# A change to a kernel

A Trainium2 kernel in raw Bass. Each change is traced through the code before it is run; then its result is given, and at the end why.

## The inputs

From the reference program:

~~~python
D_MODEL = 1024
BATCH = 1
SEQ = 512
DEPTH = 1
GRID_W = 64
CTX_LEN = 256
N_Q_HEADS = 8
N_KV_HEADS = 2
HEAD_DIM = 64
GROUP = N_Q_HEADS // N_KV_HEADS
ATTN_DIM = N_Q_HEADS * HEAD_DIM
KV_DIM = N_KV_HEADS * HEAD_DIM
CONV_DIM = D_MODEL - ATTN_DIM
MIX_DIM = ATTN_DIM + CONV_DIM
CONV_K = 3
OFF_K = ATTN_DIM
OFF_V = OFF_K + KV_DIM
OFF_B = OFF_V + KV_DIM
OFF_C = OFF_B + CONV_DIM
OFF_U = OFF_C + CONV_DIM
MIX_IN_DIM = OFF_U + CONV_DIM
D_FF = 2816
N_MOD = 9
ROPE_THETA = 10000.0
Q_BLOCK = 128
ATTN_SCALE = HEAD_DIM ** -0.5
EPS = 1e-6
CHUNK = 64
N_META = 16
DN_HEADS = 8
DN_DK = 128
DN_DV = 256
DN_CONV = 4
DN_QK = DN_HEADS * DN_DK
DN_V = DN_HEADS * DN_DV
SB_HEADS = 8
SB_DH = 128
SB_W = SB_HEADS * SB_DH
SB_BLOCK = 128
D_FF_2 = -(-8 * D_MODEL // (3 * 256)) * 256
PROJ_WIDTH = 2 * DN_QK + 2 * DN_V + 2 * DN_HEADS + 3 * SB_W + 2 * D_MODEL
RMS_EPS = 1e-6
L2_EPS = 1e-6
_drawn_inputs = setup_inputs
def setup_inputs(seed=0):
    out = dict(first_inputs(seed))
    for name, value in second_inputs(seed + 1).items():
        if name != "x":
            out[name + "_2"] = value
    return out
def setup_inputs(seed=0):
    import zlib
    import numpy as np
    out = dict(_drawn_inputs(seed))
    spreads = {}
    factors = {'norm_ffn1': 5.793,
     'q_norm': 8.0,
     'k_norm': 8.0,
     'attn_out_norm': 4.316,
     'conv_out_norm': 4.358,
     'norm_ffn2': 6.478,
     'norm_mix_gain_2': 4.062,
     'dn_out_norm_gain_2': 8.0,
     'sb_q_norm_gain_2': 27.492,
     'sb_k_norm_gain_2': 26.957,
     'norm_ffn_gain_2': 12.953}
    for name, (base, spread) in spreads.items():
        noise = np.random.default_rng([zlib.crc32(name.encode()), seed]).standard_normal(out[name].shape)
        drawn = base * np.exp(spread * noise) if base else spread * noise
        out[name] = __import__('jax').numpy.asarray(drawn.astype(out[name].dtype))
    for name, factor in factors.items():
        out[name] = (out[name] * factor).astype(out[name].dtype)
    return out
~~~

## The kernel

This version passes the check below. Parts that the changes do not touch are left out, as marked.

~~~python
from contextlib import ExitStack
import concourse.bass as bass
from concourse import mybir
BASE = 16512
TOP = 229344
P = 128
F32 = mybir.dt.float32
F32R = mybir.dt.float32r
ALU = mybir.AluOpType
ACT = mybir.ActivationFunctionType
AX = mybir.AxisListType
D = 1024
KT = 8
TX = 512
TC = 256
T1 = TX + TC
T2 = 528
NH = 8
FF = 22
# ... lines 20 to 44 left out
SIZES = [P] * 4 + [16]
# ... lines 46 to 71 left out
def delta_order():
    first = products("w_proj", [1 + j for j in range(4)] + [7 + j for j in range(4)] + [5, 6])
# ... lines 74 to 160 left out
DELTA = delta_order()
# ... lines 162 to 170 stand in the diff
    def ada(j):
        plan.extend(("w_ada", 8 * j + i, 8, False) for i in range(8))
# ... lines 173 to 205 left out
    for n, (name, i, nt, parts) in enumerate(plan):
# ... lines 207 to 217 left out
PLAN = unit_plan()
RAW, PARTS = 3, 4
UNIT = {u[:2]: n for n, u in enumerate(PLAN)}
SPLITS = [n for n, u in enumerate(PLAN) if u[3]]
SPLIT = {n: m for m, n in enumerate(SPLITS)}
ADA = {n: a for a, n in enumerate(n for n, u in enumerate(PLAN) if not u[3] and u[1] // 8 not in (2, 3, 4))}
# ... lines 224 to 229 stand in the diff
           (split_of("w_proj", 1), split_of("w_o2", 0))]
LOW = ["pool" if any(a <= m < b for a, b in _POOLED) else "dve" for m in range(len(SPLITS))]
# ... lines 232 to 234 left out
        self.order, self.last, self.held, self.of = list(banks), {}, {}, {}
    def use(self, name, sem, value, keep=False):
        bank = self.order.pop(0)
        self.of[name] = (bank, self.last.get(bank))
        self.last[bank] = (sem, value)
        if keep:
            self.held[name] = bank
        else:
            self.order.append(bank)
# ... lines 244 to 247 left out
class Line:
# ... lines 249 to 252 left out
        self.before = None
        self.table = None
    def wait_ge(self, sem, value):
        if value > self.met.get(sem.name, 0):
            self.met[sem.name] = value
            self.e.wait_ge(sem, value)
    def own(self):
        if self.before is not None:
            self.wait_ge(*self.before)
    def then_inc(self, instruction, sem):
        instruction.then_inc(sem, 1)
        self.sent[sem.name] = self.sent.get(sem.name, 0) + 1
        self.before = (sem, self.sent[sem.name])
# ... lines 266 to 273 left out
    def copy(self, out, in_, sem):
        self.act(out, in_, ACT.Copy, sem)
    def tt(self, out, a, b, op, sem):
        self.own()
        self.then_inc(self.e.tensor_tensor(out, a, b, op), sem)
    def ts(self, out, a, s1, s2, op0, op1, sem):
        self.own()
        if s2 is None:
            self.then_inc(self.e.tensor_scalar(out, a, s1, None, op0), sem)
        else:
            self.then_inc(self.e.tensor_scalar(out, a, s1, s2, op0, op1), sem)
    def stt(self, out, a, s, b, op0, op1, sem):
        self.own()
        self.then_inc(self.e.scalar_tensor_tensor(out=out, in0=a, scalar=s, in1=b, op0=op0, op1=op1), sem)
# ... lines 288 to 290 left out
class Signals:
# ... lines 292 to 310 stand in the diff
        self.q_raw, self.q_sq, self.q_mm, self.q_ln, self.q_v, self.q_exp = (
            new("q_raw"), new("q_sq"), new("q_mm"), new("q_ln"), new("q_v"), new("q_exp"))
# ... lines 313 to 317 left out
        self.conv_in, self.conv_u, self.conv = new("conv_in"), new("conv_u"), new("conv")
        self.dg_dve, self.dg_act, self.gate_turn, self.gate_col = (
# ... lines 320 to 327 stand in the diff
            new("p_pair"), new("p_u"), new("p_turn"), new("p_ut"), new("p_level"))
        self.p_x, self.p_xc, self.p_um, self.p_us = new("p_x"), new("p_xc"), new("p_um"), new("p_us")
        self.p_vt, self.p_vs, self.p_qg, self.p_kg = new("p_vt"), new("p_vs"), new("p_qg"), new("p_kg")
        self.s_k, self.s_r, self.s_v, self.s_vc, self.s_d, self.s_o, self.s_s, self.s_oc = (
            new("s_k"), new("s_r"), new("s_v"), new("s_vc"), new("s_d"), new("s_o"), new("s_s"), new("s_oc"))
        self.n_sq, self.n_mm, self.n_ln, self.n_v, self.n_exp, self.n_step, self.n_z, self.n_hi, self.n_lo = (
# ... lines 334 to 342 stand in the diff
        self.pv, self.oc, self.oc_hi, self.oc_lo, self.sb_branch = (
            new("pv"), new("oc"), new("oc_hi"), new("oc_lo"), new("sb_branch"))
        self.sig, self.gated = new("sig"), new("gated")
        self.mix_add, self.final, self.o2_add = new("mix_add"), new("final"), new("o2_add")
class Mem:
    def __init__(self, nc, at):
        self.nc, self.at = nc, at
    def put(self, name, shape, dt=F32):
        n = 4
        for d in shape[1:]:
            n *= d
        t = self.nc.alloc_sbuf_tensor_at(name, shape, dt, offset=self.at)
        self.at += (n + 31) // 32 * 32
        assert self.at <= TOP, (name, self.at - TOP)
        return t
class Tiles:
    def __init__(self, nc):
        mem = Mem(nc, BASE)
        self.small = mem.put("small", [P, NSMALL])
        self.const = mem.put("const", [P, NCONST])
        self.raw = [mem.put(f"w_raw{i}", [P, 8, P]) for i in range(RAW)]
        self.hi = [mem.put(f"w_hi{i}", [P, 8, P], F32R) for i in range(PARTS)]
        self.lo = [mem.put(f"w_lo{i}", [P, 8, P], F32R) for i in range(PARTS)]
        self.M = mem.put("M", [P, 9, KT, 2])
        self.AM = mem.put("AM", [P, 3, KT, 2])
        self.GM = mem.put("GM", [P, 2, KT, 2])
# ... lines 369 to 371 left out
        high = low + 2 * 4 * TX * 4 + 512
        mem = Mem(nc, high)
        self.xh = mem.put("x1h", [P, KT, T1], F32R)
        self.xl = mem.put("x1l", [P, KT, T1], F32R)
        after_xn = mem.at
        self.X = mem.put("X", [P, KT, T1])
# ... lines 378 to 383 stand in the diff
        self.row = mem.put("row", [2, 2, 512])
        t = Mem(nc, low)
# ... lines 386 to 388 left out
        self.const1 = mem.put("const1", [P, NCONST1])
# ... lines 390 to 432 left out
        self.S = mem.put("S", [P, 2 * P])
# ... lines 434 to 441 left out
        mem.at = self.fs_at
# ... lines 443 to 456 left out
    def c1(self, name):
        a, n = CONST1[name]
        return self.const1[:, a:a + n]
ADD_AT, ADD_PER = [0, 48, 72], [2, 1, 1]
SQUARES = {0: 0, 1: 1, 4: 2, 5: 3, 7: 4}
DIRECT = {2: 0, 3: 4, 6: 8}
MOD_AT, MOD_PER = {0: 0, 1: 16, 2: 32, 3: 40, 4: 48, 6: 56}, {0: 2, 1: 2, 2: 1, 3: 1, 4: 1, 6: 1}
DMM = {2: 0, 3: 3, 6: 6}
US = [0, 3, 6, 9, 11, 13, 14]
XC = [0, 2, 4, 6, 7, 8, 9]
# ... lines 467 to 473 stand in the diff
RAW_AT = {u: n + 1 for n, u in enumerate(ev[2] for ev in DELTA + STICK
# ... lines 475 to 479 left out
class Banks:
    def __init__(self, s):
# ... lines 482 to 489 stand in the diff
        r.use(("ada", 5, 1), s.ada_row, 12)
        r.use(("adaturn", 5), s.ada_m, 6)
# ... lines 492 to 556 left out
    def ada(self, r, s, j):
        r.use(("ada", j, 0), s.ada_row, 2 * j + 1)
        r.use(("ada", j, 1), s.ada_row, 2 * j + 2)
        r.use(("adaturn", j), s.ada_m, j + 1)
# ... lines 561 to 674 left out
def tensor(e, s, t, B, ps):
    w = Line(e)
    cs = t.cs
    def bank_of(name):
        bank, before = B.of[name]
        if before is not None:
            w.wait_ge(*before)
# ... lines 682 to 684 left out
    def quantum(name, i, k, xh, xl, cols, ready=None, first=0):
        m = split_of(name, i)
        nt = PLAN[SPLITS[m]][2]
        hi, lo = t.hi[m % PARTS], t.lo[m % PARTS]
        if k == 0:
            w.wait_ge(s.high, m + 1)
            low_of(m)
        out = pair(ps, bank_of(("p", m)))
        kk = (k + first) % nt
        if ready is not None:
            w.wait_ge(ready[0], ready[2] + kk + 1)
            w.wait_ge(ready[1], ready[2] + kk + 1)
        for j, (c0, n) in enumerate(cols):
            for p, (a, x) in enumerate(((hi, xh), (hi, xl), (lo, xh))):
                ins = e.matmul(out[:, 512 * j:512 * j + n], a[:, kk, :], x[:, kk, c0:c0 + n],
                               start=k == 0 and p == 0, stop=k == nt - 1 and p == 2)
        if k == nt - 1:
            w.then_inc(ins, s.product)
    def product(name, i, xh, xl, cols, ready=None, first=0):
        for k in range(PLAN[UNIT[name, i]][2]):
            quantum(name, i, k, xh, xl, cols, ready, first)
    def ada_units(j, u):
        bank = pair(ps, bank_of(("ada", j, u)))
# ... lines 708 to 715 stand in the diff
            w.then_inc(ins, s.ada)
    def ada_sum(j, u):
# ... lines 718 to 721 left out
            ins = e.matmul(bank[0:2, 0:512], t.pick[:, 2 * v:2 * v + 2], t.ada_acc[:, u, v, :], start=v == 0, stop=v == 1)
        w.then_inc(ins, s.ada_sum)
    def ada_turn(j):
        bank = pair(ps, bank_of(("adaturn", j)))
        w.wait_ge(s.ada_row, 2 * j + 2)
        for i in range(8):
            ins = e.transpose(bank[:, 2 * i:2 * i + 2], t.row[:, i // 4, (i % 4) * P:(i % 4 + 1) * P],
                              cs("ident", 2, 2))
        w.then_inc(ins, s.ada_turn)
    def ada(j):
        ada_units(j, 0)
        ada_units(j, 1)
        ada_turn(j)
    def total(occ, acc, cols):
        out = pair(ps, bank_of(("sum", occ)))
        w.wait_ge(s.const, 16)
        w.wait_ge(s.square_sum, 7 * SQUARES[occ] + 7)
        for j, (c0, n) in enumerate(cols):
            ins = e.matmul(out[:, 512 * j:512 * j + n], cs("ones"), acc[:, c0:c0 + n], start=True, stop=True)
        w.then_inc(ins, s.sum_mm)
    def total_direct(occ, sq, tiles, cols):
# ... lines 743 to 749 left out
    def ffn(n, xh, xl, hh, hl, cols, occ):
# ... lines 751 to 759 stand in the diff
                    ada_turn(ADA_TURNS[f])
                if n == 1 and f == 0:
                    ada_turn(8)
# ... lines 763 to 770 stand in the diff
    ada_units(5, 1)
    ada_turn(5)
    ada_units(6, 0)
    ada_units(6, 1)
    for ev in QKV:
# ... lines 776 to 781 left out
        elif ev[0] == "ones":
            i = ev[1]
            out = pair(ps, bank_of(ev))
            w.wait_ge(s.const1, 16)
# ... lines 786 to 804 left out
    for ev in ATTENTION:
# ... lines 806 to 834 left out
        elif ev[0] == "mm":
            m = split_of("w_mix_in", ev[2])
            if ev[3] == 0:
                w.wait_ge(s.high, m + 1)
# ... lines 839 to 841 left out
            hi, lo = t.hi[m % PARTS], t.lo[m % PARTS]
            for p, (a, x) in enumerate(((hi, t.xh), (hi, t.xl), (lo, t.xh))):
                ins = e.matmul(out, a[:, k, :], x[:, k, 0:TX], start=k == 0 and p == 0, stop=k == KT - 1 and p == 2)
            if k == KT - 1:
                w.then_inc(ins, s.product)
# ... lines 847 to 853 left out
    for k in range(KT):
        m = split_of("w_mix_out", k)
        if k == 0:
            w.wait_ge(s.high, m + 1)
            low_of(m)
            for kk in (4, 5, 6, 7, 0, 1, 2, 3):
                at = 16 + (kk - 4 if kk >= 4 else kk + 4) + 1
                w.wait_ge(s.mod_hi, at)
                w.wait_ge(s.mod_lo, at)
                out = pair(ps, bank_of(("p", m)))
                hi, lo = t.hi[m % PARTS], t.lo[m % PARTS]
# ... lines 865 to 888 left out
        for i, (r, (c0, n)) in enumerate(((0, COLS2[0]), (0, COLS2[1]), (32, COLS2[0]), (32, COLS2[1]))):
# ... lines 890 to 896 left out
        for c0, n, C in WIDE:
# ... lines 898 to 904 left out
    def turn(h):
        UT = t.UT[h % 2]
        for i, (c0, n, C) in enumerate(WIDE):
# ... lines 908 to 914 left out
        for i, (c0, n, C) in enumerate(WIDE[:XC[lv] - XC[lv - 1]]):
# ... lines 916 to 928 left out
        c0, n, C = WIDE[0 if i in (0, 1, 3) else 1]
# ... lines 930 to 937 left out
        for i, (c0, n, C) in enumerate(WIDE[:XC[lv] - XC[lv - 1]]):
# ... lines 939 to 991 left out
        for i, (c0, n) in enumerate(COLS2):
# ... lines 993 to 996 left out
    def l2(h, i, ev):
        w.wait_ge(s.l2_sq, 2 * h + i + 1)
        for j, (c0, n) in enumerate(COLS2):
            bank = ps[:, bank_of((*ev, j)), :]
            w.then_inc(e.matmul(bank[:, 0:n], cs("ones"), t.r[0][:, c0:c0 + n], start=True, stop=True), s.l2_mm)
    def branch(h, k):
# ... lines 1003 to 1009 left out
        hi, lo = t.hi[m % PARTS], t.lo[m % PARTS]
        for j, (c0, n) in enumerate(COLS2):
# ... lines 1012 to 1050 left out
    def head_norm(h, i, ev):
        w.wait_ge(s.k_sq, 2 * h + i + 1)
        for j, (c0, n) in enumerate(COLS2):
            bank = ps[:, bank_of((*ev, j)), :]
            w.then_inc(e.matmul(bank[:, 0:n], cs("ones"), t.sr[2][:, c0:c0 + n], start=True, stop=True), s.k_mm)
    def scores(h, jb):
        n = SIZES[jb]
        w.wait_ge(s.k_norm, 3 * h + 3)
        for i, (c0, wd) in enumerate(SPANS[jb]):
# ... lines 1060 to 1062 left out
    def stick_values(h):
        w.wait_ge(s.k_raw, RAW_AT[49 + 3 * h + 2])
        for i, (c0, n, C) in enumerate(WIDE):
# ... lines 1066 to 1074 left out
        for i, (c0, wd) in enumerate(SPANS[jb]):
# ... lines 1076 to 1086 left out
        for i, (c0, wd) in enumerate(COLS2):
# ... lines 1088 to 1094 left out
    def stick_branch(h, k):
        m = split_of("w_bsb", h)
        if k == 0:
            w.wait_ge(s.high, m + 1)
# ... lines 1099 to 1102 left out
        hi, lo = t.hi[m % PARTS], t.lo[m % PARTS]
        for j, (c0, n) in enumerate(COLS2):
            for p, (a, b) in enumerate(((hi, t.sbh), (hi, t.sbl), (lo, t.sbh))):
                ins = e.matmul(out[:, 512 * j:512 * j + n], a[:, k, :], b[:, 0, c0:c0 + n], start=p == 0, stop=p == 2)
        w.then_inc(ins, s.product)
# ... lines 1108 to 1131 left out
def scalar(e, s, t, B, ps, ins, x_spill, h_spill):
# ... lines 1133 to 1135 left out
    def highs(m, last):
        while split[0] <= min(m + PARTS, last):
            n = split[0]
# ... lines 1139 to 1148 stand in the diff
        else:
            w.wait_ge(s.ada, ADA[UNIT["w_ada", 8 * j + 4 * u + 3]] + 1)
        w.wait_ge(s.ada_turn, j)
        w.copy(t.row[:, u, :], pair(ps, B.of["ada", j, u][0])[0:2, 0:512], s.ada_row)
    def ada_rows(j):
        ada_row(j, 0)
        ada_row(j, 1)
    def square(occ, k, src, acc, sq):
        if k >= 3:
            w.wait_ge(s.square_sum, 7 * SQUARES[occ] + k - 2)
        w.act(acc if k == 0 else sq[k % 2], src, ACT.Square, s.square)
    def square_direct(occ, k, src, sq):
        if k >= 2:
            w.wait_ge(s.dmm, DMM[occ] + k - 1)
# ... lines 1163 to 1171 left out
        w.act(y, tt, ACT.Exp, s.root_exp, scale=-0.5)
    def mod_hi(occ, k, hi, z):
        w.wait_ge(s.mod_ab, MOD_AT[occ] + MOD_PER[occ] * (k + 1))
        w.copy(hi[:, k, :], z[k % 4], s.mod_hi)
    def ffn(n, hh, sl, hf, cols, src, occ, acc, sq, last):
        for p, (f0, nf) in enumerate(FF_PARTS):
            def hidden(f):
                w.wait_ge(s.ff_mul, FF * n + f + 1)
                w.copy(hh[:, f - f0, :], hf[f % 2], s.ff_hi)
            for f in range(f0, f0 + nf):
# ... lines 1182 to 1187 left out
                w.wait_ge(s.product, DONE[m])
                w.wait_ge(s.ff_mul, max(FF * n + f - 1, 0))
                w.act(as_halves(sl[f % 2], cols), halves(pair(ps, B.of["p", m][0]), cols), ACT.Silu, s.ff_silu)
                highs(m, last)
            for k in range(KT):
# ... lines 1193 to 1196 left out
                if p == 2 and occ is not None and k > 0:
                    w.wait_ge(s.ff_add, added(n, p, k - 1))
                    square(occ, k - 1, src[:, k - 1, :], acc, sq)
        if occ is not None:
# ... lines 1201 to 1222 stand in the diff
    e.dma_start(x_spill, t.X[:, :, 0:TX]).then_inc(s.x_out, 16)
    ada_row(5, 0)
# ... lines 1225 to 1232 left out
    w.wait_ge(s.product, end_of("w_out1_2", KT - 1))
    w.wait_ge(s.x_out, 16)
    w.wait_ge(s.mod_ab, 32)
    e.dma_start(t.const1[:], ins["const1"]).then_inc(s.const1, 16)
    last = split_of("w_mix_in", 18)
    for ev in QKV + [("mm", None, 7, 0)]:
        if ev[0] == "mm" and ev[3] == 0:
            i = ev[2]
            if 0 < i < 7:
# ... lines 1242 to 1245 left out
                w.wait_ge(s.product, DONE[m])
# ... lines 1247 to 1252 left out
        elif ev[0] == "ones":
            i = ev[1]
            T = TX if i < 4 else T1
# ... lines 1256 to 1259 left out
        elif ev[0] == "vturn":
            m = split_of("w_mix_in", 6)
            w.wait_ge(s.product, DONE[m])
# ... lines 1263 to 1279 left out
    def conv_in(j):
        i, which = divmod(j, 3)
        m = split_of("w_mix_in", 7 + j)
        w.wait_ge(s.product, DONE[m])
# ... lines 1284 to 1303 left out
    w.wait_ge(s.product, end_of("w_mix_in", 18))
# ... lines 1305 to 1313 left out
    for occ, src in ((2, t.mixc), (3, t.att)):
# ... lines 1315 to 1321 left out
    last = split_of("w_mix_out", KT - 1)
# ... lines 1323 to 1339 left out
    last = split_of("w_out2_2", KT - 1)
# ... lines 1341 to 1351 left out
    last = split_of("w_proj", 88)
# ... lines 1353 to 1388 left out
        for c0, n, C in WIDE:
            w.act(t.DT[0:n, c0:c0 + C, 0:n], t.DT[0:n, c0:c0 + C, 0:n], ACT.Exp, s.p_exp)
        for c0, n, C in WIDE:
            w.act(t.ekd[0:n, c0:c0 + C], t.ekd[0:n, c0:c0 + C], ACT.Exp, s.p_exp)
        w.act(t.gB[:], t.gB[:], ACT.Exp, s.p_exp)
    def turn(h):
        for i, (c0, n, C) in enumerate(WIDE):
# ... lines 1396 to 1398 left out
        for i, (c0, n, C) in enumerate(WIDE[:XC[lv] - XC[lv - 1]]):
# ... lines 1400 to 1420 left out
        for i, (c0, n) in enumerate(COLS2):
# ... lines 1422 to 1441 left out
    def l2(h, i, ev):
        w.wait_ge(s.l2, 2 * h + i)
        for j, (c0, n) in enumerate(COLS2):
# ... lines 1445 to 1463 left out
        if ended is not None and ev[0] in ("mm", "branch", "silu"):
# ... lines 1465 to 1506 left out
    w.wait_ge(s.product, PRODUCT["w_bdn", 2 * NH - 1, 3])
    w.wait_ge(s.n_lo, 2 * NH)
    w.wait_ge(s.branch, KT * NH)
    def square_head(h, i):
        w.wait_ge(s.k_mm, 4 * h + 2 * i)
        w.act(t.sr[2][:], t.Fs[h % 2][:, i, :], ACT.Square, s.k_sq)
    def head_norm(h, i, ev):
        w.wait_ge(s.k_norm, 3 * h + 2 * i)
        for j, (c0, n) in enumerate(COLS2):
            w.wait_ge(s.k_mm, 4 * h + 2 * i + j + 1)
# ... lines 1517 to 1521 left out
        for i, (c0, wd) in enumerate(SPANS[jb]):
# ... lines 1523 to 1531 left out
        for i, (c0, n, C) in enumerate(WIDE):
# ... lines 1533 to 1539 left out
    def weighed(h):
        for i, (c0, n) in enumerate(COLS2):
# ... lines 1542 to 1544 left out
        if h > 0:
            w.wait_ge(s.product, PRODUCT["w_bsb", h - 1, KT - 1])
# ... lines 1547 to 1549 left out
        if ended is not None and ev[0] in ("mm", "branch", "qsq", "ksq"):
# ... lines 1551 to 1580 left out
    last = len(SPLITS) - 1
    w.wait_ge(s.product, end_of("w_proj", 88))
# ... lines 1583 to 1593 left out
def vector(e, s, t, B, ps):
    w = Line(e)
    sm, cs = t.sm, t.cs
    split = [0, 0]
# ... lines 1598 to 1607 stand in the diff
                acc = t.ada_acc[:, u, c, :]
                if k == 0:
# ... lines 1610 to 1612 left out
    def lows(m, last):
        while split[0] <= min(m + PARTS, last):
            n = split[0]
            split[0] += 1
            for at in range(split[1], SPLITS[n]):
                if at in ADA_V:
                    ada_weigh(*divmod(PLAN[at][1], 8))
            split[1] = SPLITS[n]
# ... lines 1621 to 1627 stand in the diff
        ap = pair(ps, B.of["adaturn", j][0])
        w.wait_ge(s.ada_turn, j + 1)
# ... lines 1630 to 1636 stand in the diff
    def root(occ, v, tt, y):
# ... lines 1638 to 1641 left out
    def mod_lo(occ, k, lo, hi, z):
        w.wait_ge(s.mod_hi, KT * occ + k + 1)
        w.tt(lo[:, k, :], z, hi[:, k, :].bitcast(F32), ALU.subtract, s.mod_lo)
    def modulate(occ, x, y, groups, i, j, hi, lo, z, beside=None):
        for k in range(KT):
            zk = z[k % 4]
            if k >= 4:
                w.wait_ge(s.mod_hi, KT * occ + k - 3)
# ... lines 1650 to 1656 stand in the diff
            if k:
                mod_lo(occ, k - 1, lo, hi, z[(k - 1) % 4])
            if beside is not None and k == 6:
                beside()
        mod_lo(occ, KT - 1, lo, hi, z[(KT - 1) % 4])
    def gained(occ, x, y, gain, hi, lo, z):
        for k in range(KT):
            if k >= 4:
                w.wait_ge(s.mod_hi, KT * occ + k - 3)
# ... lines 1666 to 1669 left out
    def ffn(n, x, hh, hl, sl, hf, cols, groups, gate, last):
        def gated_product(f, m):
            w.wait_ge(s.product, DONE[m])
            w.wait_ge(s.ff_silu, FF * n + f + 1)
            if f >= 2:
                w.wait_ge(s.ff_hi, FF * n + f - 1)
            w.tt(as_halves(hf[f % 2], cols), as_halves(sl[f % 2], cols), halves(pair(ps, B.of["p", m][0]), cols),
                 ALU.mult, s.ff_mul)
        def hidden(f, f0):
            w.wait_ge(s.ff_hi, FF * n + f + 1)
            w.tt(hl[:, f - f0, :], hf[f % 2], hh[:, f - f0, :].bitcast(F32), ALU.subtract, s.ff_lo)
        def add(k, m):
            w.wait_ge(s.product, DONE[m])
# ... lines 1683 to 1690 left out
        for p, (f0, nf) in enumerate(FF_PARTS):
            for f in range(f0, f0 + nf):
# ... lines 1693 to 1700 left out
                if n == 0:
                    if f - 1 in ADA_TURNS:
# ... lines 1703 to 1712 stand in the diff
                    gated_product(f0 + nf - 1, m - 1)
# ... lines 1714 to 1720 left out
        add(KT - 1, split_of(f"w_out{n + 1}_2", KT - 1))
# ... lines 1722 to 1734 stand in the diff
    root_v(1, D, f[2], COLS1)
# ... lines 1736 to 1739 left out
    w.wait_ge(s.product, end_of("w_out1_2", KT - 1))
    w.wait_ge(s.mod_hi, 2 * KT)
    ada(6)
    w.wait_ge(s.const1, 16)
    for ev in QKV:
        if ev[0] == "ones":
            i = ev[1]
            T = TX if i < 4 else T1
            raw, v, tt, y = (a[:, 0:T] for a in t.qk[i % 2][0:4])
# ... lines 1749 to 1755 left out
        elif ev[0] == "rot":
            i = ev[1]
            raw, v, tt, y = (a[:] for a in t.qk[i % 2][0:4])
# ... lines 1759 to 1774 left out
    def largest(n):
# ... lines 1776 to 1778 left out
        w.then_inc(e.reduce_max(x[:, 0:1], pair(ps, B.of["score", n][0])[:, 0:T1], AX.X), s.softmax)
# ... lines 1780 to 1786 left out
    def convolved(i):
        m = split_of("w_mix_in", 9 + 3 * i)
        w.wait_ge(s.product, DONE[m])
# ... lines 1790 to 1811 left out
    w.wait_ge(s.product, end_of("w_mix_in", 18))
# ... lines 1813 to 1819 left out
    last = split_of("w_mix_out", KT - 1)
# ... lines 1821 to 1853 left out
    last = split_of("w_out2_2", KT - 1)
# ... lines 1855 to 1863 left out
    last = split_of("w_proj", 88)
# ... lines 1865 to 1891 left out
        for c0, n, C in WIDE:
# ... lines 1893 to 1909 left out
        for c0, n, C in WIDE:
# ... lines 1911 to 1917 left out
        for c0, n, C in WIDE:
# ... lines 1919 to 1923 left out
        for i, (c0, n, C) in enumerate(WIDE):
# ... lines 1925 to 1936 left out
        c0, n, C = WIDE[0 if i in (0, 1, 3) else 1]
# ... lines 1938 to 1948 left out
        for i, (c0, n, C) in enumerate(WIDE[:XC[lv] - XC[lv - 1]]):
# ... lines 1950 to 1977 left out
        for i, (c0, n) in enumerate(COLS2):
# ... lines 1979 to 1990 left out
    def l2(h, i, ev):
        y = t.r[5][:]
        for j, (c0, n) in enumerate(COLS2):
# ... lines 1994 to 2002 stand in the diff
        u = split_of("w_bdn", 2 * h + k // 4)
        w.wait_ge(s.product, PRODUCT["w_bdn", 2 * h + k // 4, k % 4])
# ... lines 2005 to 2011 left out
    w.wait_ge(s.mod_hi, 5 * KT)
# ... lines 2013 to 2057 left out
    def head_norm(h, i, ev):
        v, tt, y = t.sr[5][:], t.sr[0][:], t.sr[1][:]
        for j, (c0, n) in enumerate(COLS2):
# ... lines 2061 to 2069 stand in the diff
            w.ts(dst, dst, float(P) ** -0.5, None, ALU.mult, None, s.k_norm)
    def softplus(h, jb):
        n, lo = SIZES[jb], jb * P
# ... lines 2073 to 2077 left out
    def less(h, jb):
        n, lo = SIZES[jb], jb * P
        for i, (c0, wd) in enumerate(SPANS[jb]):
# ... lines 2081 to 2085 left out
    def strict(h, jb):
        n, lo = SIZES[jb], jb * P
# ... lines 2088 to 2090 left out
    def stick_branch(h, k):
        w.wait_ge(s.product, PRODUCT["w_bsb", h, k])
# ... lines 2093 to 2132 left out
    w.wait_ge(s.product, end_of("w_proj", 88))
    last = len(SPLITS) - 1
# ... lines 2135 to 2137 left out
    for k in range(KT):
        m = split_of("w_o2", k)
        lows(m - 1, last)
        w.wait_ge(s.product, DONE[m])
# ... lines 2142 to 2147 left out
def gpsimd(e, s, t, B):
# ... lines 2149 to 2151 left out
    def lows(m, last):
        while split[0] <= min(m + PARTS, last):
            n = split[0]
# ... lines 2155 to 2161 stand in the diff
            w.wait_ge(s.square, KT * SQUARES[occ] + k + 1)
            w.tt(acc, acc, sq[k % 2], ALU.add, s.square_sum)
    def modulate(occ, root, x, y, z):
        w.wait_ge(s.root, 3 * (root + 1))
        for k in (2, 5):
            if k >= 4:
                w.wait_ge(s.mod_hi, KT * occ + k - 3)
                w.wait_ge(s.mod_lo, KT * occ + k - 3)
            w.tt(z[k % 4], x[:, k, :], y, ALU.mult, s.mod_pool)
    w.memset(t.pick[:], 0.0, s.pick)
# ... lines 2172 to 2179 stand in the diff
    w.wait_ge(s.x_out, 16)
    w.wait_ge(s.mod_lo, 2 * KT)
    w.wait_ge(s.mod_hi, 2 * KT)
    w.memset(t.cu[:], 0.0, s.zeros)
    w.memset(t.vp[:], 0.0, s.zeros)
    last = split_of("w_mix_in", 18)
    w.wait_ge(s.const1, 16)
# ... lines 2187 to 2201 left out
    w.wait_ge(s.mod_lo, 5 * KT)
    w.wait_ge(s.mod_hi, 5 * KT)
    w.memset(t.craw[:], 0.0, s.zeros)
    w.memset(t.gbt[:], 0.0, s.zeros)
    last = split_of("w_proj", 88)
    lows(split_of("w_proj", 0), last)
    def decay(h):
        for i, (c0, n, C) in enumerate(WIDE):
# ... lines 2210 to 2213 left out
        for i, (c0, n, C) in enumerate(WIDE[:XC[lv] - XC[lv - 1]]):
# ... lines 2215 to 2223 left out
        if ended is not None and ev[0] in ("mm", "branch", "silu"):
# ... lines 2225 to 2254 left out
        if ended is not None and ev[0] in ("mm", "branch"):
# ... lines 2256 to 2261 left out
    sums(7, t.f2[5][:], [t.f2[2][:], t.f2[3][:]])
# ... lines 2263 to 2269 stand in the diff
                w.wait_ge(s.low_pool if LOW[m] == "pool" else s.low_dve, LOW_COUNT[m])
            elif before in ADA:
# ... lines 2272 to 2278 stand in the diff
def program(nc, ins, out):
# ... lines 2280 to 2298 left out
    def put(name, a, at=0):
        c[:, CONST[name][0] + at:CONST[name][0] + at + a.shape[1]] = a
# ... lines 2301 to 2338 left out
    def put(name, v, rows=P):
        s, n = SMALL[name]
        sm[0:rows, s:s + n] = v
# ... lines 2342 to 2395 left out
    ins = {n: nc.dram_tensor("in_" + n, v.shape, F32, kind="ExternalInput").ap() for n, v in a.items()}
# ... lines 2397 to 2401 left out
~~~

## The check

Each version is built for the chip and then run in the instruction-level simulator with its race detector on. The run must end, and the outputs must be finite and agree with the reference within bounds. A version can fail by a data race, a semaphore race, a deadlock, NaN or inf, wrong values, a read of memory that it has not written, or a refusal by the build. The simulator fills memory that was never written with NaN and refuses most reads of bytes that still belong to an earlier tile.

## Change 1, to the kernel above

~~~diff
--- before.py
+++ after.py
@@ -162,9 +162,9 @@
 STICK = stick_order()
 QKV = qkv_order()
 ATTENTION = attention_order()
-ADA_UNITS = {f: [(2, 2 * f), (2, 2 * f + 1)] for f in range(4)}
+ADA_UNITS = {1: [(2, 0), (2, 1), (2, 2)], 2: [(2, 3), (2, 4), (2, 5)], 3: [(2, 6), (2, 7)]}
 ADA_UNITS.update({f: [(3 + (f - 4) // 8, (f - 4) % 8)] for f in range(4, 20)})
-ADA_SUMS = {2: (2, 0), 4: (2, 1), 8: (3, 0), 12: (3, 1), 16: (4, 0), 20: (4, 1)}
+ADA_SUMS = {3: (2, 0), 4: (2, 1), 8: (3, 0), 12: (3, 1), 16: (4, 0), 20: (4, 1)}
 ADA_TURNS = {5: 2, 13: 3, 21: 4}
 def unit_plan():
     plan = []
@@ -224,6 +224,10 @@
 ADA_V = {n: a for a, n in enumerate(n for n, u in enumerate(PLAN) if not u[3] and u[1] // 8 in (2, 3, 4))}
 PRODUCT = {u: n + 1 for n, u in enumerate(finish_order(PLAN))}
 DONE = [PRODUCT[(*PLAN[n][:2], {"w_bdn": 3, "w_bsb": 7}.get(PLAN[n][0], 0))] for n in SPLITS]
+EARLY = {n: divmod(n - RAW, 3) for n in range(RAW, RAW + 12)}
+def ring(n):
+    r = n if n < RAW else n - len(EARLY)
+    return r % RAW, r // RAW + 1
 def split_of(name, i):
     return SPLIT[UNIT[name, i]]
 _POOLED = [(split_of("w_mix_in", 0), split_of("w_mix_out", 0)),
@@ -292,19 +296,21 @@
     def __init__(self, nc, ctx):
         def new(name):
             return ctx.enter_context(nc.semaphore(name))
-        self.small, self.const, self.x, self.const1 = new("small"), new("const"), new("x"), new("const1")
+        self.small, self.const, self.const1 = new("small"), new("const"), new("const1")
+        self.x = [new("x_first"), new("x_second")]
         self.x_out, self.x_back, self.meta = new("x_out"), new("x_back"), new("meta")
         self.h_out, self.h_back, self.out = new("h_out"), new("h_back"), new("out")
         self.raw = [new(f"raw{i}") for i in range(RAW)]
+        self.early = [new(f"early{i}") for i in range(len(EARLY) // 3)]
         self.high, self.low_dve, self.low_pool = new("high"), new("low_dve"), new("low_pool")
         self.product, self.ada = new("product"), new("ada")
         self.ada_v, self.ada_sum, self.pick = new("ada_v"), new("ada_sum"), new("pick")
         self.silu_c, self.ada_row, self.ada_turn, self.ada_m = new("silu_c"), new("ada_row"), new("ada_turn"), new("ada_m")
-        self.gains = new("gains")
+        self.step = new("step")
         self.square, self.square_sum, self.sum_mm = new("square"), new("square_sum"), new("sum_mm")
         self.dsq, self.dmm = new("dsq"), new("dmm")
         self.root_ln, self.root_v, self.root_exp, self.root = new("root_ln"), new("root_v"), new("root_exp"), new("root")
-        self.mod_dve, self.mod_pool, self.mod_ab = new("mod_dve"), new("mod_pool"), new("mod_ab")
+        self.mod_pool, self.mod_ab = new("mod_pool"), new("mod_ab")
         self.mod_hi, self.mod_lo = new("mod_hi"), new("mod_lo")
         self.ff_silu, self.ff_mul, self.ff_hi, self.ff_lo, self.ff_add = (
             new("ff_silu"), new("ff_mul"), new("ff_hi"), new("ff_lo"), new("ff_add"))
@@ -320,8 +326,8 @@
             new("dg_dve"), new("dg_act"), new("gate_turn"), new("gate_col"))
         self.d_raw, self.d_tap, self.d_silu, self.z_raw, self.z_silu = (
             new("d_raw"), new("d_tap"), new("d_silu"), new("z_raw"), new("z_silu"))
-        self.l2_sq, self.l2_mm, self.l2_ln, self.l2_v, self.l2_exp, self.l2_step, self.l2 = (
-            new("l2_sq"), new("l2_mm"), new("l2_ln"), new("l2_v"), new("l2_exp"), new("l2_step"), new("l2"))
+        self.l2_sq, self.l2_mm, self.l2_ln, self.l2_v, self.l2_exp, self.l2 = (
+            new("l2_sq"), new("l2_mm"), new("l2_ln"), new("l2_v"), new("l2_exp"), new("l2"))
         self.p_bc, self.p_gb, self.p_dt, self.p_exp, self.p_incl, self.p_gl, self.p_lt = (
             new("p_bc"), new("p_gb"), new("p_dt"), new("p_exp"), new("p_incl"), new("p_gl"), new("p_lt"))
         self.p_pair, self.p_u, self.p_turn, self.p_ut, self.p_level = (
@@ -334,9 +340,8 @@
             new("n_sq"), new("n_mm"), new("n_ln"), new("n_v"), new("n_exp"), new("n_step"), new("n_z"),
             new("n_hi"), new("n_lo"))
         self.branch = new("branch")
-        self.k_raw, self.k_sq, self.k_mm, self.k_ln, self.k_v, self.k_exp, self.k_step, self.k_norm = (
-            new("k_raw"), new("k_sq"), new("k_mm"), new("k_ln"), new("k_v"), new("k_exp"), new("k_step"),
-            new("k_norm"))
+        self.k_raw, self.k_sq, self.k_mm, self.k_ln, self.k_v, self.k_exp, self.k_norm = (
+            new("k_raw"), new("k_sq"), new("k_mm"), new("k_ln"), new("k_v"), new("k_exp"), new("k_norm"))
         self.z_mm, self.z_copy, self.z_abs, self.z_ln, self.z_sp, self.vt_mm, self.vt = (
             new("z_mm"), new("z_copy"), new("z_abs"), new("z_ln"), new("z_sp"), new("vt_mm"), new("vt"))
         self.w_mm, self.w_sub, self.w_exp, self.w_out = new("w_mm"), new("w_sub"), new("w_exp"), new("w_out")
@@ -378,6 +383,8 @@
         self.h1h = mem.put("h1h", [P, 8, T1], F32R)
         self.h1l = mem.put("h1l", [P, 8, T1], F32R)
         t = Mem(nc, low)
+        self.early = Mem(nc, after_xn + 4 * KT * T1).put("w_early", [P, len(EARLY), 2, 512])
+        self.z1 = Mem(nc, after_xn - 4 * KT * T1).put("z1", [P, KT, T1])
         self.f1 = [(t if i < 5 else mem).put(f"f1_t{i}", [P, T1]) for i in range(6)]
         self.ada_acc = mem.put("ada_acc", [P, 2, 2, 512])
         mem.at = max(mem.at, TOP - 4224)
@@ -467,7 +474,7 @@
 SPANS = [[(0, 264), (264, 264)]] + [[(jb * P, T2 - jb * P)] for jb in range(1, 5)]
 SPAN_AT = [0, 2, 3, 4, 5, 6]
 W_AT = {4: 0, 3: 1, 2: 2, 1: 3, 0: 4}
-POOLED = {0: 0, 1: 2, 3: 4}
+POOLED = {1: 0, 3: 2}
 SUB_AT = {4: 0, 3: 2, 2: 4, 1: 6, 0: 8}
 def added(n, p, k):
     return ADD_AT[n] + ADD_PER[n] * (KT * p + k + 1)
@@ -482,8 +489,10 @@
         self.of = {}
         r = Ring([0, 1, 2, 3])
         self.ada(r, s, 0)
+        r.use(("ada", 1, 0), s.ada_row, 3)
         r.use(("sum", 0), s.root_v, 1)
-        self.ada(r, s, 1)
+        r.use(("ada", 1, 1), s.ada_row, 4)
+        r.use(("adaturn", 1), s.ada_m, 2)
         self.ffn(r, s, 0)
         r.use(("ada", 5, 0), s.ada_row, 11)
         r.use(("sum", 1), s.root_v, 2)
@@ -708,8 +717,13 @@
         w.wait_ge(s.silu_c, 1)
         for v in range(4):
             n = UNIT["w_ada", 8 * j + 4 * u + v]
-            w.wait_ge(s.raw[n % RAW], 16 * (n // RAW + 1))
-            a = t.raw[n % RAW][:].rearrange("p a b -> p (a b)").rearrange("p (a b) -> p a b", a=2)
+            if n in EARLY:
+                w.wait_ge(s.early[EARLY[n][0]], 16)
+                a = t.early[:, n - RAW, :, :]
+            else:
+                slot, turn = ring(n)
+                w.wait_ge(s.raw[slot], 16 * turn)
+                a = t.raw[slot][:].rearrange("p a b -> p (a b)").rearrange("p (a b) -> p a b", a=2)
             for i in range(2):
                 k = 2 * v + i
                 ins = e.matmul(bank[0:2, 0:512], t.sc[:, 2 * k:2 * k + 2], a[:, i, :], start=k == 0, stop=k == KT - 1)
@@ -751,9 +765,13 @@
         name = f"w_in{n + 1}"
         for p, (f0, nf) in enumerate(FF_PARTS):
             for f in range(f0, f0 + nf):
-                ready = (s.mod_hi, s.mod_lo, KT * occ) if f == 0 else None
-                product(name, f, xh, xl, cols, ready)
-                product(name, FF + f, xh, xl, cols)
+                if f == 0:
+                    for k in range(KT):
+                        quantum(name, f, k, xh, xl, cols, (s.mod_hi, s.mod_lo, KT * occ))
+                        quantum(name, FF + f, k, xh, xl, cols)
+                else:
+                    product(name, f, xh, xl, cols)
+                    product(name, FF + f, xh, xl, cols)
                 if n == 0 and f in ADA_SUMS:
                     ada_sum(*ADA_SUMS[f])
                 if n == 0 and f in ADA_TURNS:
@@ -763,8 +781,10 @@
             for k in range(KT):
                 product(f"w_out{n + 1}_{p}", k, hh, hl, cols, (s.ff_hi, s.ff_lo, FF * n + f0) if k == 0 else None)
     ada(0)
+    ada_units(1, 0)
     total(0, t.f1[5], COLS1)
-    ada(1)
+    ada_units(1, 1)
+    ada_turn(1)
     ffn(0, t.xh, t.xl, t.h1h, t.h1l, COLS1, 0)
     ada_units(5, 0)
     total(1, t.f1[5], COLS1)
@@ -1139,10 +1159,11 @@
             split[0] += 1
             at = SPLITS[n]
             nt = PLAN[at][2]
-            w.wait_ge(s.raw[at % RAW], 16 * (at // RAW + 1))
+            slot, filled = ring(at)
+            w.wait_ge(s.raw[slot], 16 * filled)
             if n >= PARTS:
                 w.wait_ge(s.product, DONE[n - PARTS])
-            w.copy(t.hi[n % PARTS][:, 0:nt, :], t.raw[at % RAW][:, 0:nt, :], s.high)
+            w.copy(t.hi[n % PARTS][:, 0:nt, :], t.raw[slot][:, 0:nt, :], s.high)
     def ada_row(j, u):
         if j in (2, 3, 4):
             w.wait_ge(s.ada_sum, 2 * (j - 2) + u + 1)
@@ -1201,22 +1222,26 @@
             w.wait_ge(s.ff_add, added(n, 2, KT - 1))
             square(occ, KT - 1, src[:, KT - 1, :], acc, sq)
     e.dma_start(t.small[:], ins["small"]).then_inc(s.small, 16)
+    for i in range(2):
+        e.dma_start(t.X[:, 4 * i:4 * i + 4, :].rearrange("p a b -> p (a b)"),
+                    ins["x"][:, 4 * T1 * i:4 * T1 * (i + 1)]).then_inc(s.x[i], 16)
     e.dma_start(t.const[:], ins["const"]).then_inc(s.const, 16)
-    e.dma_start(t.X[:].rearrange("p a b -> p (a b)"), ins["x"]).then_inc(s.x, 16)
     w.wait_ge(s.small, 16)
     w.act(t.sc[:], sm("c", 0, 16), ACT.Silu, s.silu_c)
-    w.wait_ge(s.x, 16)
     for k in range(KT):
+        w.wait_ge(s.x[k // 4], 16)
         square(0, k, t.X[:, k, :], t.f1[5][:], [t.f1[0][:], t.f1[1][:]])
     ada_rows(0)
     w.wait_ge(s.const, 16)
     root_ln(0, D, t.f1[3][:], COLS1)
     root_exp(t.f1[4][:], t.f1[3][:])
-    ada_rows(1)
+    ada_row(1, 0)
+    last = split_of("w_out1_2", KT - 1)
+    highs(split_of("w_in1", FF) - PARTS, last)
+    ada_row(1, 1)
     z1 = [a[:] for a in t.f1[0:4]]
     for k in range(KT):
         mod_hi(0, k, t.xh, z1)
-    last = split_of("w_out1_2", KT - 1)
     highs(split_of("w_in1", 0) - 1, last)
     ffn(0, t.h1h, [a[:] for a in t.f1[0:2]], [a[:] for a in t.f1[2:4]], COLS1, t.X, 1, t.f1[5][:],
         [t.f1[0][:], t.f1[1][:]], last)
@@ -1598,10 +1623,11 @@
     def ada_weigh(j, v):
         n = UNIT["w_ada", 8 * j + v]
         u = v // 4
-        w.wait_ge(s.raw[n % RAW], 16 * (n // RAW + 1))
+        slot, filled = ring(n)
+        w.wait_ge(s.raw[slot], 16 * filled)
         w.wait_ge(s.ada_sum, max(2 * (j - 3) + u + 1, 0))
         w.wait_ge(s.silu_c, 1)
-        a = t.raw[n % RAW][:].rearrange("p a b -> p (a b)").rearrange("p (a b) -> p a b", a=2)
+        a = t.raw[slot][:].rearrange("p a b -> p (a b)").rearrange("p (a b) -> p a b", a=2)
         for i in range(2):
             k = 2 * (v % 4) + i
             for c in range(2):
@@ -1621,7 +1647,7 @@
             if LOW[n] == "dve":
                 nt = PLAN[SPLITS[n]][2]
                 w.wait_ge(s.high, n + 1)
-                w.tt(t.lo[n % PARTS][:, 0:nt, :], t.raw[SPLITS[n] % RAW][:, 0:nt, :],
+                w.tt(t.lo[n % PARTS][:, 0:nt, :], t.raw[ring(SPLITS[n])[0]][:, 0:nt, :],
                      t.hi[n % PARTS][:, 0:nt, :].bitcast(F32), ALU.subtract, s.low_dve)
     def ada(j):
         bias = sm("b_ada", 8 * j, 8).unsqueeze(2).broadcast_to([P, 8, 2])
@@ -1630,7 +1656,7 @@
         w.tt(t.M[:, j, :, :], ap[:, 0:16].rearrange("p (a b) -> p a b", b=2), bias, ALU.add, s.ada_m)
     def scales(i, j, gain):
         g = sm(gain, 0, 8).unsqueeze(2).broadcast_to([P, KT, 2])
-        w.stt(t.AM[:, i, :, :], t.M[:, j, :, :], 1.0, g, ALU.add, ALU.mult, s.gains)
+        w.stt(t.AM[:, i, :, :], t.M[:, j, :, :], 1.0, g, ALU.add, ALU.mult, s.step)
     def root_v(occ, dim, v, cols):
         w.wait_ge(s.root_ln, occ + 1)
         w.ts(as_halves(v, cols), halves(pair(ps, B.of["sum", occ][0]), cols), 1.0 / dim, EPS, ALU.mult, ALU.add, s.root_v)
@@ -1650,7 +1676,7 @@
             if k % 3 == 2:
                 w.wait_ge(s.mod_pool, POOLED[occ] + k // 3 + 1)
             else:
-                w.tt(zk, x[:, k, :], y, ALU.mult, s.mod_dve)
+                w.tt(zk, x[:, k, :], y, ALU.mult, s.step)
             for g, (c0, n) in enumerate(groups):
                 w.ts(zk[:, c0:c0 + n], zk[:, c0:c0 + n], t.AM[:, i, k, g:g + 1], t.M[:, j, k, g:g + 1], ALU.mult,
                      ALU.add, s.mod_ab)
@@ -1703,10 +1729,10 @@
                         ada(ADA_TURNS[f - 1])
                 elif n == 1 and f == 1:
                     ada(8)
-                    w.ts(t.GM[:, 1, :, :], t.M[:, 8, :, :], 0.5, None, ALU.mult, None, s.gains)
+                    w.ts(t.GM[:, 1, :, :], t.M[:, 8, :, :], 0.5, None, ALU.mult, None, s.step)
                 lows(m, last)
             if n == 0 and p == 0:
-                w.ts(t.GM[:, 0, :, :], t.M[:, 2, :, :], 0.5, None, ALU.mult, None, s.gains)
+                w.ts(t.GM[:, 0, :, :], t.M[:, 2, :, :], 0.5, None, ALU.mult, None, s.step)
             for k in range(KT):
                 m = split_of(f"w_out{n + 1}_{p}", k)
                 if k == 0:
@@ -1722,13 +1748,26 @@
     G1 = [(0, TX), (TX, TC)]
     f = [a[:] for a in t.f1]
     w.wait_ge(s.small, 16)
+    for k in range(1, KT):
+        w.wait_ge(s.square, k + 1)
+        w.tt(f[5], f[5], f[k % 2], ALU.add, s.square_sum)
     ada(0)
     root_v(0, D, f[2], COLS1)
     root(0, f[2], f[3], f[4])
+    for k in range(KT):
+        w.tt(t.z1[:, k, :], t.X[:, k, :], f[4], ALU.mult, s.step)
+    last = split_of("w_out1_2", KT - 1)
+    lows(split_of("w_in1", FF) - PARTS, last)
     ada(1)
     scales(0, 1, "norm_ffn1")
-    modulate(0, t.X, f[4], G1, 0, 0, t.xh, t.xl, f[0:4])
-    last = split_of("w_out1_2", KT - 1)
+    for k in range(KT):
+        w.wait_ge(s.mod_hi, max(k - 3, 0))
+        for g, (c0, n) in enumerate(G1):
+            w.ts(f[k % 4][:, c0:c0 + n], t.z1[:, k, c0:c0 + n], t.AM[:, 0, k, g:g + 1], t.M[:, 0, k, g:g + 1], ALU.mult,
+                 ALU.add, s.mod_ab)
+        if k:
+            mod_lo(0, k - 1, t.xl, t.xh, f[(k - 1) % 4])
+    mod_lo(0, KT - 1, t.xl, t.xh, f[(KT - 1) % 4])
     lows(split_of("w_in1", 0) - 1, last)
     ffn(0, t.X, t.h1h, t.h1l, f[0:2], f[2:4], COLS1, G1, t.GM[:, 0], last)
     scales(1, 4, "norm_mix")
@@ -1994,9 +2033,9 @@
             w.wait_ge(s.l2_ln, 4 * h + 2 * i + j + 1)
             w.ts(t.r[1][:, c0:c0 + n], ps[:, B.of[(*ev, j)][0], 0:n], 1.0, EPS, ALU.mult, ALU.add, s.l2_v)
         w.wait_ge(s.l2_exp, 2 * h + i + 1)
-        w.stt(t.r[2][:], y, -0.5, t.r[1][:], ALU.mult, ALU.mult, s.l2_step)
-        w.tt(t.r[2][:], t.r[2][:], y, ALU.mult, s.l2_step)
-        w.stt(y, t.r[2][:], 1.5, y, ALU.add, ALU.mult, s.l2_step)
+        w.stt(t.r[2][:], y, -0.5, t.r[1][:], ALU.mult, ALU.mult, s.step)
+        w.tt(t.r[2][:], t.r[2][:], y, ALU.mult, s.step)
+        w.stt(y, t.r[2][:], 1.5, y, ALU.add, ALU.mult, s.step)
         dst = t.QK[h % 3][:, i, :]
         w.stt(dst, dst, float(P) ** -0.5 if i == 0 else 1.0, y, ALU.mult, ALU.mult, s.l2)
     def branch(h, k):
@@ -2061,9 +2100,9 @@
             w.wait_ge(s.k_ln, 4 * h + 2 * i + j + 1)
             w.ts(v[:, c0:c0 + n], ps[:, B.of[(*ev, j)][0], 0:n], 1.0 / P, EPS, ALU.mult, ALU.add, s.k_v)
         w.wait_ge(s.k_exp, 2 * h + i + 1)
-        w.stt(tt, y, -0.5, v, ALU.mult, ALU.mult, s.k_step)
-        w.tt(tt, tt, y, ALU.mult, s.k_step)
-        w.stt(y, tt, 1.5, y, ALU.add, ALU.mult, s.k_step)
+        w.stt(tt, y, -0.5, v, ALU.mult, ALU.mult, s.step)
+        w.tt(tt, tt, y, ALU.mult, s.step)
+        w.stt(y, tt, 1.5, y, ALU.add, ALU.mult, s.step)
         dst = t.Fs[h % 2][:, i, :]
         w.stt(dst, dst, sm("sbq" if i == 0 else "sbk"), y, ALU.mult, ALU.mult, s.k_norm)
         if i == 0:
@@ -2155,7 +2194,7 @@
             split[0] += 1
             if LOW[n] == "pool":
                 w.wait_ge(s.high, n + 1)
-                w.tt(t.lo[n % PARTS][:], t.raw[SPLITS[n] % RAW][:], t.hi[n % PARTS][:].bitcast(F32), ALU.subtract,
+                w.tt(t.lo[n % PARTS][:], t.raw[ring(SPLITS[n])[0]][:], t.hi[n % PARTS][:].bitcast(F32), ALU.subtract,
                      s.low_pool)
     def sums(occ, acc, sq):
         for k in range(1, KT):
@@ -2172,8 +2211,6 @@
     w.memset(t.pick[:, 0:1], 1.0, s.pick)
     w.memset(t.pick[:, 3:4], 1.0, s.pick)
     f = [a[:] for a in t.f1]
-    sums(0, f[5], f[0:2])
-    modulate(0, 0, t.X, f[4], f[0:4])
     sums(1, f[5], f[0:2])
     modulate(1, 1, t.X, f[4], f[0:4])
     w.wait_ge(s.product, end_of("w_out1_2", KT - 1))
@@ -2263,7 +2300,13 @@
 def sync(e, s, t, ins, out):
     w = Line(e)
     for n, (name, i, nt, parts) in enumerate(PLAN):
-        before = n - RAW
+        if n in EARLY:
+            g, first = EARLY[n]
+            if first == 0:
+                e.dma_start(t.early[:, 3 * g:3 * g + 3, :, :].rearrange("p a b c -> p a (b c)"),
+                            ins[name][i:i + 3].rearrange("a p b -> p a b")).then_inc(s.early[g], 16)
+            continue
+        before = n - RAW if n >= 2 * RAW + len(EARLY) else n - RAW - len(EARLY)
         if before >= 0:
             if PLAN[before][3]:
                 m = SPLIT[before]
@@ -2272,7 +2315,8 @@
                 w.wait_ge(s.ada, ADA[before] + 1)
             else:
                 w.wait_ge(s.ada_v, 4 * (ADA_V[before] + 1))
-        e.dma_start(t.raw[n % RAW][:, 0:nt, :].rearrange("p a b -> p (a b)"), ins[name][i]).then_inc(s.raw[n % RAW], 16)
+        slot = ring(n)[0]
+        e.dma_start(t.raw[slot][:, 0:nt, :].rearrange("p a b -> p (a b)"), ins[name][i]).then_inc(s.raw[slot], 16)
     w.wait_ge(s.ff_add, added(2, 2, KT - 1))
     e.dma_start(out, t.H[:, :, 16:T2]).then_inc(s.out, 16)
     w.wait_ge(s.out, 16)
~~~

### Trace

1. Diff hunks in order.
 - `ADA_UNITS`/`ADA_SUMS`: w_ada block 2 goes to f=1..3; its first sum moves from f=2 to f=3.
 - `EARLY`, `ring`: units 3..14 leave the 3-slot raw ring.
 - `Signals`: `x` becomes two semaphores, `early` four; `gains`, `mod_dve`, `l2_step`, `k_step` become `step`.
 - `Tiles`: `early` is placed past X, `z1` over `xl`.
 - `POOLED` loses key 0.
 - `Banks`: `sum 0` moves between the two ada-1 rows.
 - Tensor: early reads, interleaved f=0 products, `total(0)` later.
 - Scalar: `ring` slots, x in halves, `highs` before `ada_row(1, 1)`.
 - Vector: `ring`, the occ-0 `square_sum` adds, `z1`, its own modulation.
 - Gpsimd: `sums(0,...)` and `modulate(0,...)` removed.
 - Sync: four early DMAs, a new `before`.

2. Ring arithmetic. `ring(0..2)` gives slots 0..2, turn 1. `ring(15)` has r=3: slot 0, turn 2; `ring(17)`: slot 2, turn 2; `ring(18)`: slot 0, turn 3. In `sync`, the threshold is 2*3+12=18: n=15,16,17 wait for units 0,1,2; n=18 waits for 15, the previous user of slot 0. A middle unit, n=40: r=28, slot 1; its predecessor 37 has r=25, slot 1. Each refill waits for its own slot's last reader.

3. Early buffer. Its bytes per partition are 12*2*512*4 = 49152. It starts after X (4*8*768=24576 bytes), where `h1h` and `h1l` (24576 each) stand, so it covers exactly those two. Can the FFN write `h1h` while PE still reads early weights? `hidden` waits `s.ff_mul`, which follows `s.product` of a w_in1 product, issued on PE after both ada blocks. MATMULs complete in program order by the Trainium skill's TensorE page, so the reads are over. PE waits `s.early[g]` for 16, one DMA per semaphore; groups 3-5, 6-8, 9-11, 12-14 fill entries 0..11, and PE reads `n - RAW`. Nothing is read unwritten here.

4. `z1` sits at `after_xn - 24576`, the bytes of `xl`. `mod_lo(0, k - 1, ...)` overwrites row k-1 after the `ts` pair has read `z1` row k-1, on the same engine, with `own()` between. PE reads `xl` rows only behind `s.mod_lo`. The overlay holds.

5. Start-up order. Scalar squares wait x half k//4; DVE reads X for `z1` after `s.square` reached 8, behind both halves. Square k=3 needs `square_sum` 1, which DVE supplies first thing. PE `total(0)` needs 7 of them. Banks: ada 0 takes 0,1,2; (1,0) takes 3; sum takes 0 behind `ada_row` 1; (1,1) takes 1 behind `ada_row` 2; the turn takes 2 behind `ada_m` 1. Scalar then copies splits 0 and 1 (if the hidden plan puts them at units 16 and 17) without needing PE's turn 1. No cycle appears.

6. Interleaved f=0: `quantum` for m and m+1 alternates over k. Each has its own bank pair by its own name, so the start flag of one cannot clear the other's bits. At k=7, m increments `product` first, then m+1, the same order as `DONE`. `lows`/`highs` with m=-1 cover splits 0..3, and block-2 weighing now begins after f=1. With sum 0 at f=3, its units 0..3 lie at f=1,2, one f earlier, as formerly. The placing loop in `unit_plan` is left out.

7. `POOLED`: with occ 0 gone, pool modulation of occ 1 yields `mod_pool` 1,2 and the next user starts at 2. The table agrees. The new DVE modulation gives two `mod_ab` per k, matching `MOD_AT[0]`, `MOD_PER[0]`.

8. Moved adds. Vector now runs `w.tt(f[5], f[5], f[k % 2], ALU.add, s.square_sum)` seven times, while gpsimd's `sums(1, f[5], f[0:2])` still increments `s.square_sum`. Global totals hold: `total(1)` waits 7*1+7=14, and DVE plus Pool give 7+7. Is the semaphore also used as a private completion count? `then_inc` does `self.sent[sem.name] = self.sent.get(sem.name, 0) + 1` and `self.before = (sem, self.sent[sem.name])`; `own()` waits on that. `gpsimd` has its own Line, as `vector` does `w = Line(e)`; the `sent` initialisation is left out, but it is reached through `self` and counts what that Line sends.

9. Pool by hand in `sums(1)`. Before the change, occ 0 had made Pool's count 7, so k=1 of occ 1 recorded 8 and k=2 waited for 8. After the change Pool's first add at k=1 records `before = (square_sum, 1)`, while its real increment takes the semaphore from 7 to 8. At k=2, `own()` waits for 1, already met by DVE's first add. At k=4 it waits for 3; at k=7 for 6; all met long before.

10. Does another wait order Pool's add k before add k+1? `sums` also waits `s.square >= 8 + k + 1`. Scalar's square k waits `square_sum >= 7 + k - 2`, so seeing square k+1 proves add k-1 only (for k=1, square 2 proves no add). Add k itself is unproved. Yet add k+1 reads and rewrites `f[5]`, which add k writes. The Trainium skill's GPSIMD page says completion gates only what waits on the instruction's semaphore, and its sharp case is another core's partitions; here partitions coincide, so silicon might keep the order per core. Bass nevertheless lists same-engine waits as often required, and `Line.own` supplies one for every `tt`. That wait has now become empty.

11. Is it instead a semaphore race? DVE's seven increments precede Pool's first through FFN 0, `ff_add` and `s.square`, so increments do not compete. What is left is read-after-write and write-after-write on `f1[5]` with nothing ordering them. Later Pool sums inherit the lag of 7.

12. Weighing. Ring, overlays, banks and start-up hold. The empty self-wait in `sums(1)` occurs on every schedule, and a detector that asks for a semaphore between dependent Pool instructions should report `f1[5]`. The remaining doubt is whether in-order Pool work is accepted as ordered. The forecast is a data race on the occ-1 accumulator.

Verdict before the run: it fails with a data race (chance of passing: 23 in 100).

### Result

The version failed with a data race.

~~~text
RaceCondition: Single-core race (core 0)
READ(const_50) without proper synchronization with prior op WRITE(const_50) that updates const to 16, but this READ only waited on const >= 0. The prior op is SDMA packets on HWDGE queue of Activation (qActDynamicHW) engines 0,1,2,3,4,5,6,7,8,9,10,11,12,13,14,15 (#3 on engine 0).
Prior Instruction I-1015 : ACT DMACopy out=[dt.float32@const_50_set:[[1537, 128], [1, 1537]]] in=[dt.float32@in_const_set:[[1537, 128], [1, 1537]]] queue=qActDynamicHW mode=Copy oob_is_err=True cce_op=AluOpType.bypass single_packet=False ant_dge_precooked=True  update:S[const]+=16
Current Instruction I-12374 :  PE Matmult wait:S[ada_row]>=2 out=[dt.float32@ps_set+2048:[[4096, 128], [1, 2]]] in=[dt.float32@const_50_set:[[1537, 2], [1, 2]], dt.float32@row_81_set:[[1024, 2], [1, 128]]] start_tensor_calc=True stop_tensor_calc=True is_transpose=True tile_size=(32, 128) tile_position=(0, 0) 
~~~

## Why change 1 failed

Another version passed the same check. Against the failing version:

~~~diff
--- before.py
+++ after.py
@@ -308,6 +308,7 @@
         self.silu_c, self.ada_row, self.ada_turn, self.ada_m = new("silu_c"), new("ada_row"), new("ada_turn"), new("ada_m")
         self.step = new("step")
         self.square, self.square_sum, self.sum_mm = new("square"), new("square_sum"), new("sum_mm")
+        self.first_sum = new("first_sum")
         self.dsq, self.dmm = new("dsq"), new("dmm")
         self.root_ln, self.root_v, self.root_exp, self.root = new("root_ln"), new("root_v"), new("root_exp"), new("root")
         self.mod_pool, self.mod_ab = new("mod_pool"), new("mod_ab")
@@ -466,6 +467,8 @@
         return self.const1[:, a:a + n]
 ADD_AT, ADD_PER = [0, 48, 72], [2, 1, 1]
 SQUARES = {0: 0, 1: 1, 4: 2, 5: 3, 7: 4}
+def summed(occ, s, n):
+    return (s.first_sum, n) if occ == 0 else (s.square_sum, 7 * (SQUARES[occ] - 1) + n)
 DIRECT = {2: 0, 3: 4, 6: 8}
 MOD_AT, MOD_PER = {0: 0, 1: 16, 2: 32, 3: 40, 4: 48, 6: 56}, {0: 2, 1: 2, 2: 1, 3: 1, 4: 1, 6: 1}
 DMM = {2: 0, 3: 3, 6: 6}
@@ -737,6 +740,7 @@
         w.then_inc(ins, s.ada_sum)
     def ada_turn(j):
         bank = pair(ps, bank_of(("adaturn", j)))
+        w.wait_ge(s.const, 16)
         w.wait_ge(s.ada_row, 2 * j + 2)
         for i in range(8):
             ins = e.transpose(bank[:, 2 * i:2 * i + 2], t.row[:, i // 4, (i % 4) * P:(i % 4 + 1) * P],
@@ -749,7 +753,7 @@
     def total(occ, acc, cols):
         out = pair(ps, bank_of(("sum", occ)))
         w.wait_ge(s.const, 16)
-        w.wait_ge(s.square_sum, 7 * SQUARES[occ] + 7)
+        w.wait_ge(*summed(occ, s, 7))
         for j, (c0, n) in enumerate(cols):
             ins = e.matmul(out[:, 512 * j:512 * j + n], cs("ones"), acc[:, c0:c0 + n], start=True, stop=True)
         w.then_inc(ins, s.sum_mm)
@@ -1176,7 +1180,7 @@
         ada_row(j, 1)
     def square(occ, k, src, acc, sq):
         if k >= 3:
-            w.wait_ge(s.square_sum, 7 * SQUARES[occ] + k - 2)
+            w.wait_ge(*summed(occ, s, k - 2))
         w.act(acc if k == 0 else sq[k % 2], src, ACT.Square, s.square)
     def square_direct(occ, k, src, sq):
         if k >= 2:
@@ -1750,7 +1754,7 @@
     w.wait_ge(s.small, 16)
     for k in range(1, KT):
         w.wait_ge(s.square, k + 1)
-        w.tt(f[5], f[5], f[k % 2], ALU.add, s.square_sum)
+        w.tt(f[5], f[5], f[k % 2], ALU.add, s.first_sum)
     ada(0)
     root_v(0, D, f[2], COLS1)
     root(0, f[2], f[3], f[4])
~~~

The message names I-1015, the DMA that fills `const`, and a PE `is_transpose=True` matmult reading `const` and `row`, which had waited only for `ada_row>=2`. With output width 2 and `cs("ident", 2, 2)`, that is `ada_turn(0)`. Its only printed waits are the bank's and `w.wait_ge(s.ada_row, 2 * j + 2)`.

Before the change, the `const` DMA was issued ahead of `x` on the Activation queue, and Scalar ran `w.wait_ge(s.x, 16)` before `ada_rows(0)`. Both transfers span 128 partitions, so all 16 engines. The Trainium skill's DMA page says a semaphore increment lands only after every earlier write from that engine. `x` at 16 therefore proved `const` landed, and `ada_row` carried that to PE.

The change issues both `x` halves first and `const` after. Scalar's own `w.wait_ge(s.const, 16)` still follows `ada_rows(0)`, and PE's first `const` wait is in `total(0)`, later than the turn. Nothing orders the read.

Rule (DMA page): a full count proves landing, the transfer's own or that of a later transfer of the same queue on the same 16 engines; the message shows that this read had only `const >= 0`. The repair's `w.wait_ge(s.const, 16)` in `ada_turn` cures it. A chip is exposed too: a late `const` would give a wrong transpose (not run).

The trace in hindsight. Right by a wrong cause: the report is `const` read by `ada_turn(0)`, not `f1[5]` on Pool. The deciding check was missing: step 1 lists "x in halves" without `const` moving behind it, and step 5 never tests the turn's `ident` operand.
False: step 12, "Ring, overlays, banks and start-up hold"; start-up has the `const` race.
The other numbers recount. Steps 8 to 10 stand on the printed lines, apart from the left-out start of `sent` and the left-out line that gives `gpsimd` its `w`: Pool counts 1 while `square_sum` stands at 8. The result settles nothing about it, since the run stopped earlier; whether the checker flags it is not run. The passing version lacks it, DVE using `s.first_sum`. Step 5 rests on a guess about units 16 and 17, and step 6's "begins after f=1" on the left-out placing loop.

To carry over. When a change reorders DMAs on one queue, list every reader that was covered only by a wait on a later transfer of that queue, and look for its own wait.
